# A change to a kernel

A Trainium2 kernel in raw Bass. Each change is traced through the code before it is run; then its result is given, and at the end why.

## The inputs

From the reference program:

~~~python
D_MODEL = 1024
BATCH = 1
SEQ = 512
DEPTH = 1
N_HEADS = 8
HEAD_DIM = 64
ATTN_WIDTH = N_HEADS * HEAD_DIM
KV_RANK = 128
IDX_HEADS = 8
IDX_DIM = 64
TOPK_MAX = 256
Q_BLOCK = 128
CHUNK = 128
GMLP_GROUPS = 4
GMLP_GROUP_DIM = 128
GMLP_WIDTH = GMLP_GROUPS * GMLP_GROUP_DIM
NUM_BUCKETS = 32
MAX_DISTANCE = 128
N_GROUPS = 4
EXPERTS_PER_GROUP = 8
N_EXPERTS = N_GROUPS * EXPERTS_PER_GROUP
TOP_K_INNER = 2
D_FF_EXPERT = 256
EPS = 1e-6
IN_SIZES = (ATTN_WIDTH, KV_RANK, IDX_HEADS * IDX_DIM, IDX_DIM, IDX_HEADS, GMLP_WIDTH, GMLP_WIDTH, D_MODEL, D_MODEL)
IN_COLS = ATTN_WIDTH + KV_RANK + IDX_HEADS * IDX_DIM + IDX_DIM + IDX_HEADS + 2 * GMLP_WIDTH + 2 * D_MODEL
DEPTH_2 = 2
N_HEADS_2 = 16
ATTN_WIDTH_2 = N_HEADS_2 * HEAD_DIM
DILATED_PATTERNS = ((128, 1), (512, 4), (2048, 16))
N_GROUPS_2 = len(DILATED_PATTERNS)
FOX_Q_BLOCK = 128
ROT_DIM = HEAD_DIM // 4
ROPE_THETA = 500000.0
D_FF = -(-8 * D_MODEL // (3 * 256)) * 256
RMS_EPS = 1e-6
NEG_INF = -1e30
def setup_inputs(seed=0):
    out = dict(first_inputs(seed))
    for name, value in second_inputs(seed + 1).items():
        if name != "x":
            out[name + "_2"] = value
    return out
def setup_inputs(seed=0):
    import zlib
    import numpy as np
    out = dict(_drawn_inputs(seed))
    spreads = {}
    factors = {'kv_norm_g': 4.367,
     'ln_v_g': 8.0,
     'ln_v_b': 5.228,
     'b_spatial': 8.0,
     'norm1_g': 3.17,
     'router_expert_b': 2.69,
     'final_norm_g': 4.301,
     'a_norm_2': 8.0,
     'b_norm_2': 6.675,
     'final_norm_2': 7.146,
     'ffn_norm_2': 5.805}
    for name, (base, spread) in spreads.items():
        noise = np.random.default_rng([zlib.crc32(name.encode()), seed]).standard_normal(out[name].shape)
        drawn = base * np.exp(spread * noise) if base else spread * noise
        out[name] = __import__('jax').numpy.asarray(drawn.astype(out[name].dtype))
    for name, factor in factors.items():
        out[name] = (out[name] * factor).astype(out[name].dtype)
    return out
~~~

## The kernel

This version passes the check below. Parts that the changes do not touch are left out, as marked.

~~~python
import concourse.bass as bass
from concourse import mybir
from contextlib import ExitStack
F32 = mybir.dt.float32
F32R = mybir.dt.float32r
I32 = mybir.dt.int32
ALU = mybir.AluOpType
ACT = mybir.ActivationFunctionType
AXX = mybir.AxisListType.X
P = 128
T = 512
NT = T // P
D = 1024
# ... lines 14 to 17 left out
NE = 32
NG = 4
EPG = NE // NG
FE = 256
# ... lines 22 to 29 left out
R = 64
SLOTS = 50
TRIPS = SLOTS // 2 - 1
# ... lines 33 to 43 left out
C_COS = C_SLOT + R
# ... lines 45 to 59 left out
def two_blocks_kernel(nc, a):
# ... lines 61 to 81 left out
    slot_rows = small("slot_rows", [R, SLOTS], I32)
# ... lines 83 to 85 left out
    gather_rows = small("gather_rows", [R, 2], I32)
    scatter_rows = small("scatter_rows", [R, 2], I32)
# ... lines 88 to 142 left out
    both = at("both", AR + 26.75, [P, NT, NE])
# ... lines 144 to 157 left out
    row_hot = at("row_hot", AR + 88, [P, 2 * NT, R])
# ... lines 159 to 163 left out
    xg = at("xg", 29, [R, 2, D])
    xt = at("xt", AR + 24, [P, 2, KD, 2 * R], F32R)
    lower = at("lower", AR + 81, [R, 2 * FE])
    gated = at("gated", AR + 83, [R, 2 * FE])
    sg = at("sg", AR + 85, [R, FE])
    he = at("he", AR + 86, [R, FE])
    het = at("het", AR + 87, [P, 2, R])
    y_out = at("y_out", AR + 88, [R, 2, D])
# ... lines 172 to 209 left out
    bank = [ctx.enter_context(nc.psum_tensor(f"bank{i}", [P, 512], F32)) for i in range(8)]
    G = bank[0:4]
# ... lines 212 to 312 left out
    m_scat0 = sem("m_scat0")
    m_scat1 = sem("m_scat1")
# ... lines 315 to 321 left out
    m_down = sem("m_down")
    m_y = sem("m_y")
# ... lines 324 to 387 left out
    def _(sp):
        def load(n, slot, pieces):
            if not isinstance(n, int) or n >= 2:
# ... lines 391 to 434 left out
        with sp.Fori(0, 4) as i:
# ... lines 436 to 449 left out
        for half in range(2):
            for i in range(2):
                load_wide(B_WOUT + 2 * half + i, a["w_out"][0], 4 * i, 512 * half)
# ... lines 453 to 455 left out
        def slot_of(j):
            return sp.value_load(slot_expert[0:1, bass.ds(j, 1)] if not isinstance(j, int)
# ... lines 458 to 495 left out
        def next_down(j, b):
            e = slot_of(j)
            sp.wait_ge(m_down, j - 1)
            down(w_ring[b], e, m_dn[b])
        sp.wait_ge(rt_tables, 1)
        n_less = sp.value_load(trips[0:1, 1:2], min_val=NE // 2 - 1, max_val=TRIPS - 1)
        n_less2 = sp.value_load(trips[0:1, 2:3], min_val=NE // 2 - 2, max_val=TRIPS - 2)
        next_up(3, 1)
        next_up(4, 0)
        sp.wait_ge(m_down, 1)
        sp.dma_start(gw1[:, :], a["final_norm_g"].partition_broadcast(P)).then_inc(gw1_loaded, 16)
        with sp.Fori(2, n_less) as i:
# ... lines 508 to 511 left out
        next_down(2 * n_less2 + 1, 1)
        next_up(2 * n_less2 + 3, 1)
        next_down(2 * n_less2 + 2, 0)
        next_down(2 * n_less2 + 3, 1)
# ... lines 516 to 542 left out
        def ffn_loads(l):
            w_gu, w_dn = by_k(a["ffn_w_gu_2"][l]), a["ffn_w_down_2"][l]
            for r, chunks in enumerate(FF_ROUNDS):
                n0 = B_FFN[l] + FF_BLOCK[r]
                with sp.Fori(0, chunks // 2) as i:
# ... lines 548 to 553 left out
                for half in range(2):
                    for i in range(2):
                        n = n0 + chunks + 2 * half + i
# ... lines 557 to 559 left out
                        load(n, n % 2, [(dst[:, k:k + kn // 2, :],
                                         src[:, k0 + k:k0 + k + kn // 2, 512 * half:512 * half + 512])
# ... lines 562 to 576 left out
        for kh in range(2):
            for half in range(2):
                load_wide(B_BOUT + 2 * kh + half, a["b_w_out_2"][0], 4 * kh, 512 * half)
# ... lines 580 to 585 left out
    def _(pe):
        def phase_mark():
            pe.drain().then_inc(phase_done, 1)
# ... lines 589 to 627 left out
        def by_rows(n, mov_k, act, k0, kn, outs, free, done, start, stop, order=0):
            block_ready(n)
            wh, wl = weights(n % 2, mov_k)
            for t in range(NT):
                if start and free is not None:
# ... lines 633 to 649 left out
        def tall(n, j0, before=None):
# ... lines 651 to 704 left out
        with pe.Fori(0, 2) as it:
# ... lines 706 to 815 left out
        def rows_out(n0, act, out, free, before=None):
            for half in range(2):
                for kh in range(2):
                    if before and half == 0:
                        before(kh)
                    def wait_free(t):
                        if half:
# ... lines 823 to 825 left out
                    by_rows(n0 + 2 * half + kh, 4, act, 4 * kh, 4, G, wait_free, out, kh == 0, kh == 1)
# ... lines 827 to 844 left out
        for c in range(2 * NT):
            last = pe.matmul(SB[0][0:R, 0:SLOTS], row_hot[:, c, :], slot_hot[:, c, :], start=(c == 0), stop=(c == 2 * NT - 1))
# ... lines 847 to 849 left out
        def rows_come(b, uses):
            pe.wait_ge(m_gath[b], 16 * uses)
        def turn_rows(j, b):
            for k in range(KD):
                last = pe.transpose(TB[b][:, k * R:(k + 1) * R], xg[:, b, k * P:(k + 1) * P], ident[0:R, 0:R])
            last.then_inc(m_turned, 1)
        def turn_he():
            for c in range(2):
                last = pe.transpose(SB[0][:, c * R:(c + 1) * R], he[:, c * P:(c + 1) * P], ident[0:R, 0:R])
            last.then_inc(m_he_turned, 1)
        def up(j, b, before):
            pe.wait_ge(m_xt, j + 1)
            pe.wait_ge(m_high, 2 * j + 2)
            for k in range(KD):
                if k == KD - 1 and before is not None:
                    pe.wait_ge(m_he, before + 1)
                pe.matmul(G[b][:, :], xt[:, b, k, :], up_high[:, b, k, :], start=(k == 0), stop=False)
            if before is not None:
# ... lines 868 to 872 left out
        def down(j, b, uses, come=None):
            pe.wait_ge(m_het, j + 1)
            if isinstance(j, int) and j == 0:
                pe.wait_ge(m_first, 48)
                w = w_first[:, 2, :].rearrange("p (k n) -> p k n", k=2)
            else:
                pe.wait_ge(m_dn[b], 16 * uses)
                w = w_ring[b][:, 2, :].rearrange("p (k n) -> p k n", k=2)
            pe.wait_ge(m_y, j + 1)
            for c in range(2):
                for half in range(2):
                    if come and c + half == 2:
                        come()
                    last = pe.matmul(G[2 + half][0:R, :], het[:, c, :], w[:, c, 512 * half:512 * half + 512],
                                     start=(c == 0), stop=(c == 1))
            last.then_inc(m_down, 1)
        n_trips = pe.value_load(trips[0:1, 0:1], min_val=NE // 2, max_val=TRIPS)
# ... lines 890 to 897 left out
        with pe.Fori(1, n_trips) as i:
# ... lines 899 to 904 left out
        pe.wait_ge(m_he, 2 * n_trips)
        pe.matmul(SB[1][0:R, 0:R], ident[:, 0:R], ident[:, 0:R], start=True, stop=True)
        turn_he()
        down(2 * n_trips - 1, 1, n_trips)
# ... lines 909 to 1015 left out
        def swiglu(l):
            for r, chunks in enumerate(FF_ROUNDS):
# ... lines 1018 to 1053 left out
                with pe.Fori(1, chunks // 2) as i:
                    up(i, False)
                for half in range(2):
                    outs = bank[4:8] if half == 0 else bank[0:4]
                    for i in range(2):
                        n = n0 + chunks + 2 * half + i
                        kn = min(4, chunks - 4 * i)
                        if half == 0:
# ... lines 1062 to 1151 left out
    def _(act):
        def phase_mark():
            act.drain().then_inc(phase_done, 1)
# ... lines 1155 to 1157 left out
        def split_high(n, slot, uses):
            act.wait_ge(raw_loaded[slot], 32 * uses)
            act.activation(w_high[:, slot, :], raw[:, slot, :], ACT.Copy).then_inc(high_done, 1)
# ... lines 1161 to 1173 left out
        def turned_high(dst, scale=None):
# ... lines 1175 to 1177 left out
            kw = {} if scale is None else {"scale": scale}
            act.activation(dst, TB[m % 2][:, :], ACT.Copy, **kw).then_inc(turn_high, 1)
        def turned_norm(g):
            for c in range(KD):
                turned_high(h_high[:, c, :], None if g is None else gcol[:, g, c:c + 1])
# ... lines 1183 to 1204 left out
        for i in range(2):
            for m in range(2):
                take(4 + 2 * i + m, qT[:, 2 * i + m, :], ACT.Copy)
            ahead(B_Q + i)
        chunk[0] += 2
        for i in range(2):
            for m in range(2):
                take(8 + 2 * i + m, qiT[:, 2 * i + m, :], ACT.Copy)
# ... lines 1213 to 1232 left out
        with act.Fori(0, 2) as it:
# ... lines 1234 to 1237 left out
                    act.activation(gates[:, bass.ds(4 * it + 2 * c + m, 1), :],
                                   G[j % 4][:, :].rearrange("p (o n) -> p o n", o=1), ACT.Sigmoid)\
                       .then_inc(in_evac, 1)
                n = B_GATES + c
                split_high(None, n % 2, (n + 2) // 2 + 1 + it)
        act.wait_ge(ln_var, 1)
        act.activation(rms[:, :], msq[:, :], ACT.Sqrt).then_inc(ln_root, 1)
        for m in range(4):
            act.wait_ge(kv_out, m + 1)
            act.activation(KT[:, m, :], G[m][:, :], ACT.Copy).then_inc(kv_copied, 1)
        phase_end(1)
        for t in range(NT):
            act.wait_ge(kv_out, 5 + t)
            act.activation(V[:, t, :], G[t][:, :], ACT.Copy).then_inc(kv_copied, 1)
        def attend(base, sc_, pt_, deep, empty, plan, blocks):
            def copy(u):
                k = (u // HH + 1) * P
                act.wait_ge(at_turned, base + u + 1)
                act.activation(pt_[:, u % deep, 0:k], T3[u % deep][:, 0:k], ACT.Copy).then_inc(at_copied, 1)
            def unit(u):
                k = (u // HH + 1) * P
                act.wait_ge(at_max, base + u + 1)
                act.activation(sc_[:, u % 3, 0:k], sc_[:, u % 3, 0:k], ACT.Exp, bias=nmx[:, u:u + 1],
                               accum_out=rsum[:, u:u + 1]).then_inc(at_prob, 1)
                if u:
                    copy(u - 1)
            u = 0
            for i, after in enumerate(plan):
                unit(u)
                empty(i)
                unit(u + 1)
                blocks(i)
                for u in range(u + 2, u + after):
                    unit(u)
                u = sum(plan[:i + 1])
            while u < NT * HH:
                unit(u)
                u += 1
            copy(NT * HH - 1)
        def take_gate(i):
            act.wait_ge(in_out, 28 + i + 1)
            act.activation(gates[:, 8 + i, :], G[2 + i % 2][:, :], ACT.Copy).then_inc(in_evac, 1)
        def gate_blocks(i):
            if i % 2:
                ahead(B_GATES + 4 + i // 2)
        attend(0, sc, PT, 2, take_gate, GATE_UNITS, gate_blocks)
        act.wait_ge(in_evac, 32)
        for i in range(0, 8, 4):
            act.activation(gates[:, 8 + i:12 + i, :], gates[:, 8 + i:12 + i, :], ACT.Sigmoid)
        for m in range(4):
            turned_high(h_high[:, m, :])
        phase_end(2)
        for b in range(4):
            act.wait_ge(pj_out, 4 * (b + 1))
            ahead(B_PROJ + b)
            if b % 2:
                for m in range(4):
                    c = 4 * (b // 2) + m
                    act.wait_ge(pj_sum, c + 1)
                    act.activation(merged_high[:, c, :], gates[:, c, :], ACT.Copy).then_inc(pj_high, 1)
        phase_mark()
        def rows_ahead(n0, out, free, r, more=True):
            for half in range(2):
                half_read()
                if more or half == 0:
                    ahead(n0 + 2 * half)
                if half == 0:
                    act.wait_ge(out, 4)
                    ahead(n0 + 1)
            for t in range(NT):
                norm_tile(NT * r + t, t, free, NT + t + 1)
            if more:
                act.wait_ge(out, 8)
                ahead(n0 + 3)
        rows_ahead(B_WOUT, wo_out, wo_free, 1, False)
        phase_end(4)
        act.wait_ge(rt_loaded, 64)
        act.activation(rt_split[:, :, 0:36], rt_raw[:, :, :], ACT.Copy).then_inc(rt_high_done, 1)
        turned_norm(None)
        act.wait_ge(rt_exp_in, 1)
# ... lines 1318 to 1323 stand in the diff
               .then_inc(m_het, 1)
        def up_part(ring, b, q):
            act.activation(up_high[:, b, :, FE * q:FE * q + FE], ring[:, q, :].rearrange("p (k n) -> p k n", k=KD),
                           ACT.Copy).then_inc(m_high, 1)
        def up_next(j, b, uses, q):
            act.wait_ge(m_up[b][q], 16 * uses)
            if q == 0 and (not isinstance(j, int) or j >= 2):
                act.wait_ge(m_gu, j - 1)
            up_part(w_ring[b], b, q)
        def rows_high(j, b):
            act.wait_ge(m_turned, j + 1)
            if not isinstance(j, int) or j >= 2:
                act.wait_ge(m_gu, j - 1)
            act.activation(xt[:, b, :, 0:R], TB[b][:, :].rearrange("p (k n) -> p k n", k=KD), ACT.Copy)\
               .then_inc(m_xt_high, 1)
        def gate(j, b):
            act.wait_ge(m_gu, j + 1)
            if not isinstance(j, int) or j >= 1:
                act.wait_ge(m_gated, 2 * j)
            act.activation(lower[:, :], G[b][R:2 * R, :], ACT.Copy).then_inc(m_lower, 1)
            act.wait_ge(m_gated, 2 * j + 1)
            act.activation(sg[:, :], gated[:, 0:FE], ACT.Silu).then_inc(m_silu, 1)
        act.wait_ge(m_first, 48)
        for q in range(2):
            up_part(w_first, 0, q)
        for q in range(2):
            up_next(1, 1, 1, q)
# ... lines 1351 to 1373 stand in the diff
        for i, (second, t) in enumerate(TWO_NORMS):
            if second:
                norm_tile(2 * NT + i, t, nm_rows, 2 * NT + TWO_NORMS.index((0, t)) + 1)
            else:
                norm_tile(2 * NT + i, t, y_summed, t + 1)
        phase_end(7)
        turned_norm(2)
        phase_mark()
        def empty_group(v, i):
            kind, t = divmod(i, NT)
            n, m = B_DIL + (3 * v + kind) * 2, 12 * v + i
            if t == NT - 1:
                half_read()
                ahead(n)
            act.wait_ge(dl_out, m + 1)
            dst = dV[:, v % 2, t, :] if kind == 2 else qk[:, 4 * kind + t, :]
            act.activation(dst, G[2 + m % 2][:, :], ACT.Copy).then_inc(dl_evac, 1)
        def next_block(v, i):
            if i % NT == NT - 1:
                ahead(B_DIL + (3 * v + i // NT) * 2 + 1)
        for i in range(12):
            empty_group(0, i)
            next_block(0, i)
        unit0 = 32
        for v in range(6):
            g = v % 3
            chunk[0] += 8
            hu = 2 if g == 0 else 4
            w = T // hu
            per_tile = HH // hu
            units = NT * per_tile
            def copy(u):
                act.wait_ge(at_turned, unit0 + u + 1)
                act.activation(dPT[:, u % 3, :], TB[u % 2][:, :], ACT.Copy).then_inc(at_copied, 1)
            def unit(u):
                act.wait_ge(at_max, unit0 + u + 1)
                for e in range(hu):
                    col = HH * (u // per_tile) + first_head(u % per_tile, hu) + 2 * e
                    last = act.activation(dsc[:, u % 3, e * w:(e + 1) * w], dsc[:, u % 3, e * w:(e + 1) * w],
                                          ACT.Exp, bias=nmx[:, col:col + 1], accum_out=rsum[:, col:col + 1])
                last.then_inc(at_prob, 1)
                if u:
                    copy(u - 1)
            u = 0
            if v < 5:
                for i in range(12):
                    for c in range(max(units_after(v)[i], 1)):
                        if units_after(v)[i]:
                            unit(u)
                            u += 1
                        if c == 0:
                            empty_group(v + 1, i)
                        if c == min(1, units_after(v)[i] - 1) or units_after(v)[i] == 0:
                            next_block(v + 1, i)
            while u < units:
                unit(u)
                u += 1
            copy(units - 1)
            act.wait_ge(at_prob, unit0 + units)
            if v:
                act.wait_ge(dl_lse_stored, 16 * v)
            act.activation(lse[:, :, :], rsum[:, :].rearrange("p (t h) -> p t h", h=HH), ACT.Ln).then_inc(dl_ln, 1)
            unit0 += units
        phase_end(9)
        act.wait_ge(mg_exp_in, 1)
        act.activation(lse3[:, :, :, :], lse3[:, :, :, :], ACT.Exp).then_inc(mg_exp, 1)
        for c in range(KD):
            turned_high(h_high[:, c, :])
        rows_ahead(B_AOUT, ao_out, ao_free, 4)
        phase_end(10)
        def swiglu(l):
            for r, chunks in enumerate(FF_ROUNDS):
                n0 = B_FFN[l] + FF_BLOCK[r]
                f0 = 22 * l + FF_CHUNK[r]
                with act.Fori(0, chunks // 2) as i:
                    for c in range(2):
                        f = f0 + c + 2 * i
                        act.wait_ge(ff_out, f + 1)
                        act.activation(silu[:, c, :], G[2 * c][:, :], ACT.Silu).then_inc(ff_silu, 1)
                        split_high(None, (n0 + c) % 2, (n0 + c + 2) // 2 + 1 + i)
                        act.wait_ge(ff_mul, f + 1)
                        act.activation(act_high[:, bass.ds(c + 2 * i, 1), :],
                                       gu[:, c, :].rearrange("p (o n) -> p o n", o=1), ACT.Copy).then_inc(ff_high, 1)
                for half in range(2):
                    n = n0 + chunks + 2 * half
                    half_read()
                    ahead(n)
                    if r == 2 and half:
                        for t in range(NT):
                            norm_tile(NT * (5 + 2 * l) + t, t, ff_down_free, (3 * l + r) * 8 + 4 + t + 1)
                    act.wait_ge(ff_down_out, (3 * l + r) * 8 + 4 * (half + 1))
# ... lines 1465 to 1469 left out
        act.activation(fw_split[:, :, 0:16], fw_raw[:, :, :], ACT.Copy).then_inc(fo_high, 1)
# ... lines 1471 to 1475 left out
        def empty_fox(hf, i):
# ... lines 1477 to 1483 left out
            if kind == 0:
                act.activation(dst, G[2 + j % 2][:, :], ACT.Copy, scale=SCALE).then_inc(fo_evac, 1)
            else:
                act.activation(dst, G[2 + j % 2][:, :], ACT.Copy).then_inc(fo_evac, 1)
# ... lines 1488 to 1517 left out
    def _(dve):
        def phase_mark():
            dve.drain().then_inc(phase_done, 1)
# ... lines 1521 to 1536 left out
        def turned_low(dst, high, scale=None):
# ... lines 1538 to 1541 left out
            if scale is None:
# ... lines 1543 to 1552 left out
        def norm_tile(q, t, dst, wide=None, turned=False):
# ... lines 1554 to 1557 left out
            if wide is None:
# ... lines 1559 to 1569 left out
        def turned_norm(g):
            for c in range(KD):
                turned_low(h_low[:, c, :], h_high[:, c, :], None if g is None else gcol[:, g, c:c + 1])
# ... lines 1573 to 1715 left out
        def onto_x(out, free, r, wide=None):
            for half in range(2):
                for t in range(NT):
                    dve.wait_ge(out, 4 * half + t + 1)
                    x = X[:, t, 512 * half:512 * half + 512]
                    add(x, G[t][:, :], x).then_inc(free, 1)
                    if half:
                        norm_tile(NT * r + t, t, xn, wide, wide is not None)
# ... lines 1724 to 1777 left out
                              in1=up_high[:, b, :, FE * q:FE * q + FE].bitcast(F32),
                              op=ALU.subtract).then_inc(m_low, 1)
        for q in range(2):
            dve.wait_ge(m_high, q + 1)
            up_part(w_first, 0, q)
        dve.wait_ge(rows_stored, 32)
        dve.wait_ge(rt_cum, 1)
        dve.tensor_copy(cum[:, :, :], SB[0][:, 0:NT * NE].rearrange("p (t e) -> p t e", e=NE))
        step(dve.tensor_copy(cnt[:, :], SB[1][:, 0:NE]))
        step(dve.tensor_scalar(ntile[:, :], cnt[:, :], float(R), None, ALU.is_gt))
        for q in range(2, T // R):
            step(dve.scalar_tensor_tensor(out=ntile[:, :], in0=cnt[:, :], scalar=float(q * R), in1=ntile[:, :],
                                          op0=ALU.is_gt, op1=ALU.add))
        step(dve.tensor_copy(scan[:, 0, :], ntile[:, :]))
        w, cur = 1, 0
        while w < NE:
            dve.tensor_copy(scan[:, 1 - cur, 0:w], scan[:, cur, 0:w])
            step(add(scan[:, 1 - cur, w:NE], scan[:, cur, w:NE], scan[:, cur, 0:NE - w]))
            w, cur = 2 * w, 1 - cur
        ends, starts = scan[:, cur, :], scan[:, 1 - cur, :]
        step(sub(starts, ends, ntile[:, :]))
        slots = cst[:, C_SLOT:C_SLOT + NE]
        step(dve.scalar_tensor_tensor(out=starts, in0=starts, scalar=float(NE - 1), in1=slots,
                                      op0=ALU.add, op1=ALU.subtract))
        over, cut, own = rv[:, 0:2, :], rv[:, 3:5, :], rv[:, 6:8, :]
        for k in range(2):
            step(mul(r2[:, :, :], pick[:, k, :, :], cum[:, :, :]))
            step(reduce(posf[:, k, :], r2[:, :, :], ALU.add))
            step(mul(r2[:, :, :], pick[:, k, :, :], starts.unsqueeze(1).broadcast_to([P, NT, NE])))
            step(reduce(rv[:, k, :], r2[:, :, :], ALU.add))
            step(mul(r2[:, :, :], pick[:, k, :, :], slots.unsqueeze(1).broadcast_to([P, NT, NE])))
            step(reduce(rv[:, 6 + k, :], r2[:, :, :], ALU.add))
        step(dve.tensor_scalar(cut, posf[:, :, :], float(R), None, ALU.is_ge))
        step(mul(over, over, cut))
        for q in range(2, T // R):
            step(dve.scalar_tensor_tensor(out=cut, in0=posf[:, :, :], scalar=float(q * R), in1=cut,
                                          op0=ALU.is_ge, op1=ALU.add))
        step(dve.scalar_tensor_tensor(out=row_of[:, :, :], in0=cut, scalar=float(-R), in1=posf[:, :, :],
                                      op0=ALU.mult, op1=ALU.add))
        step(add(posf[:, :, :], own, over))
        step(add(posf[:, :, :], posf[:, :, :], cut))
        dve.wait_ge(vec_loaded, 16 * 8)
        step(dve.tensor_scalar(id_less[:, :], ids[:, :], float(-OOB), None, ALU.add))
        for c in range(2 * NT):
            dve.tensor_scalar(row_hot[:, c, :], cst[:, C_SLOT:C_SLOT + R], row_of[:, c // NT, c % NT:c % NT + 1],
                              id_less[:, c:c + 1], ALU.is_equal, ALU.mult)
        dve.tensor_tensor(out=slot_hot[:, :, :],
                          in0=cst[:, C_SLOT:C_SLOT + SLOTS].unsqueeze(1).broadcast_to([P, 2 * NT, SLOTS]),
                          in1=posf[:, :, :].rearrange("p k t -> p (k t)").unsqueeze(2).broadcast_to([P, 2 * NT, SLOTS]),
                          op=ALU.is_equal).then_inc(rt_hot, 1)
        step(dve.tensor_tensor(out=slotf[:, :, :], in0=ends[0:1, :].unsqueeze(1).broadcast_to([1, SLOTS - NE, NE]),
                               in1=cst[0:1, C_SLOT:C_SLOT + SLOTS - NE].unsqueeze(2).broadcast_to([1, SLOTS - NE, NE]),
                               op=ALU.is_le))
        dve.wait_ge(rt_list, 1)
        dve.tensor_scalar(slot_rows[:, :], SB[0][0:R, 0:SLOTS], float(OOB), None, ALU.add).then_inc(rt_slots, 1)
        dve.tensor_copy(slote[:, 0:NE], cst[0:1, C_SLOT:C_SLOT + NE])
        step(reduce(slote[:, NE:SLOTS], slotf[:, :, :], ALU.add))
        step(dve.tensor_scalar(slot_expert[:, :], slote[:, :], float(NE - 1), None, ALU.min))
        step(dve.tensor_scalar(cnt[0:1, 0:1], ends[0:1, NE - 1:NE], float(NE), None, ALU.add))
        step(dve.tensor_scalar(slote[:, 0:TRIPS], cst[0:1, C_SLOT:C_SLOT + 2 * TRIPS:2], cnt[0:1, 0:1], None,
                               ALU.is_lt))
        step(reduce(posf[0:1, 0, 0:1], slote[:, 0:TRIPS], ALU.add))
        step(dve.tensor_scalar(posf[0:1, 0, 1:2], posf[0:1, 0, 0:1], -1.0, None, ALU.add))
        step(dve.tensor_scalar(posf[0:1, 0, 2:3], posf[0:1, 0, 0:1], -2.0, None, ALU.add))
        dve.tensor_copy(trips[:, 0:3], posf[0:1, 0, 0:3]).then_inc(rt_tables, 1)
        phase_end(5)
        m_scat = [m_scat0, m_scat1]
        m_gath = [m_gath0, m_gath1]
        def rows(j, b):
            dve.wait_ge(m_xt_high, j + 1)
            sub(xt[:, b, :, R:2 * R], TB[b][:, :].rearrange("p (k n) -> p k n", k=KD),
                xt[:, b, :, 0:R].bitcast(F32)).then_inc(m_xt, 1)
        def inner(j, b):
            dve.wait_ge(m_lower, j + 1)
            for q in range(2):
                half = slice(FE * q, FE * q + FE)
                add(gated[:, half], lower[:, half], G[b][0:R, half]).then_inc(m_gated, 1)
            dve.wait_ge(m_silu, j + 1)
            dve.wait_ge(m_gated, 2 * j + 2)
            mul(he[:, :], sg[:, :], gated[:, FE:2 * FE]).then_inc(m_he, 1)
# ... lines 1858 to 1896 stand in the diff
            dve.wait_ge(m_gath[b], 16 * n_trips + 16)
            dve.tensor_copy(xg[:, b, 0:1], G[2][0:R, 0:1])
        phase_end(6)
        dve.wait_ge(gw1_loaded, 16)
        def combine(t):
            dve.wait_ge(tile_loaded[t], 48)
            step(dve.scalar_tensor_tensor(out=X[:, t, :], in0=y_in[:, 0, t, :], scalar=gate_w[:, 0, t:t + 1],
                                          in1=X[:, t, :], op0=ALU.mult, op1=ALU.add))
            dve.scalar_tensor_tensor(out=X[:, t, :], in0=y_in[:, 1, t, :], scalar=gate_w[:, 1, t:t + 1],
                                     in1=X[:, t, :], op0=ALU.mult, op1=ALU.add).then_inc(y_summed, 1)
        combine(0)
        for i, (second, t) in enumerate(TWO_NORMS):
            if second:
                norm_tile(2 * NT + i, t, xn)
            else:
                if t + 1 < NT:
                    combine(t + 1)
                dve.wait_ge(y_summed, t + 1)
                norm_tile(2 * NT + i, t, X, gw1)
        phase_end(7)
        turned_norm(2)
        phase_mark()
        stored = [dl_stored0, dl_stored1]
        def rotate(v):
            order = min(v % 3, 1)
            dve.wait_ge(dl_evac, 12 * v + 8)
            qv = qk[:, :, :].rearrange("p a (h d) -> p a h d", h=HH)
            x1, x2 = qv[:, :, :, 0:8], qv[:, :, :, 8:16]
            cos = cst[:, C_COS + 64 * order:C_COS + 64 * order + 64].rearrange("p (a f) -> p a f", f=8)\
                .unsqueeze(2).broadcast_to([P, 8, 8, 8])
            sin = cst[:, C_SIN + 64 * order:C_SIN + 64 * order + 64].rearrange("p (a f) -> p a f", f=8)\
                .unsqueeze(2).broadcast_to([P, 8, 8, 8])
            mul(rot[:, 0], x1, cos)
            mul(rot[:, 1], x2, sin)
            mul(rot[:, 2], x2, cos)
            step(mul(rot[:, 3], x1, sin))
            sub(x1, rot[:, 0], rot[:, 1])
            add(x2, rot[:, 2], rot[:, 3]).then_inc(dl_rot, 1)
        rotate(0)
        unit0 = 32
        for v in range(6):
            g = v % 3
            for m in range(8):
                src = turned_chunk()
                dst = dqT[:, m, :] if m < 4 else dkT[:, m - 4, :]
                dve.tensor_copy(dst, src[:, :]).then_inc(turn_free, 1)
            hu = 2 if g == 0 else 4
            w = T // hu
            per_tile = HH // hu
            units = NT * per_tile
            def tile_end(t):
                dve.wait_ge(at_out, NT * (v + 1) + t + 1)
                step(dve.reciprocal(rinv[:, HH * t:HH * t + HH], rsum[:, HH * t:HH * t + HH]))
                if g and v > 1:
                    dve.wait_ge(stored[t % 2], 32 * (v - (v + 2) // 3))
                out = o_st[:, t, :] if g else xn[:, t, HALF * (v // 3):HALF * (v // 3) + HALF]
                mul(out.rearrange("p (h d) -> p h d", h=HH),
                    G[t % 2][:, :].rearrange("p (h d) -> p h d", h=HH),
                    rinv[:, HH * t:HH * t + HH].unsqueeze(2).broadcast_to([P, HH, DH])).then_inc(at_done, 1)
            for u in range(units):
                t = u // per_tile
                if g == 0:
                    m0 = C_CAUSAL + 3 * P if t else C_NONE
                else:
                    m0 = C_CAUSAL + 3 * P if g == 1 else C_CLASS
                dve.wait_ge(at_scores, unit0 + u + 1)
                if u >= 3:
                    dve.wait_ge(at_turned, unit0 + u - 2)
                view = dsc[:, u % 3, :].rearrange("p (e w) -> p e w", e=hu)
                dve.scalar_tensor_tensor(out=view, in0=SB[u % 2][:, :].rearrange("p (e w) -> p e w", e=hu),
                                         scalar=SCALE, in1=cst[:, m0:m0 + w].unsqueeze(1).broadcast_to([P, hu, w]),
                                         op0=ALU.mult, op1=ALU.add).then_inc(at_read, 1)
                dve.wait_ge(at_read, unit0 + u + 1)
                c0 = HH * t + first_head(u % per_tile, hu)
                cols = slice(c0, c0 + 2 * hu - 1, 2)
                step(dve.tensor_reduce(out=mx[:, cols], in_=view, axis=AXX, op=ALU.max))
                dve.tensor_scalar(nmx[:, cols], mx[:, cols], -1.0, None, ALU.mult)\
                   .then_inc(at_max, 1)
                if u % per_tile == 1 and t:
                    tile_end(t - 1)
# ... lines 1977 to 2011 left out
        def swiglu(l):
            for r, chunks in enumerate(FF_ROUNDS):
                f0 = 22 * l + FF_CHUNK[r]
                with dve.Fori(0, chunks // 2) as i:
# ... lines 2016 to 2022 left out
                for half in range(2):
                    outs = bank[4:8] if half == 0 else bank[0:4]
                    for t in range(NT):
                        dve.wait_ge(ff_down_out, (3 * l + r) * 8 + 4 * half + t + 1)
                        x = X[:, t, 512 * half:512 * half + 512]
                        add(x, outs[t][:, :], x).then_inc(ff_down_free, 1)
                        if r == 2 and half:
# ... lines 2030 to 2092 left out
    def _(pool):
# ... lines 2094 to 2097 left out
        def split_pairs(n0, pairs):
            with pool.Fori(0, pairs) as i:
# ... lines 2100 to 2106 left out
        m_scat = [m_scat0, m_scat1]
        pool.wait_ge(rt_slots, 1)
        pool.wait_ge(rows_stored, 32)
        def column(j):
            return slot_rows[:, j:j + 1] if isinstance(j, int) else slot_rows[:, bass.ds(j, 1)]
# ... lines 2112 to 2117 left out
        def scatter(j, b, copies):
            pool.tensor_copy(scatter_rows[:, b:b + 1], column(j)).then_inc(m_idx, 1)
            pool.wait_ge(m_idx, copies)
            pool.indirect_dma_start(out=d_y, out_offset=bass.IndirectOffsetOnAxis(ap=scatter_rows[:, b:b + 1], axis=0),
                                    in_=y_out[:, b, :], in_offset=None,
                                    bounds_check=2 * T - 1 + j, oob_is_err=False).then_inc(m_scat[b], 16)
        def step(j, b, first=False):
            pool.wait_ge(m_turned, j + 1)
            gather(j + 2, b, 2 * j + (4 if first else 3))
            if not first:
                pool.wait_ge(m_y, j + 1)
# ... lines 2129 to 2132 left out
        n_trips = pool.value_load(trips[0:1, 0:1], min_val=NE // 2, max_val=TRIPS)
        step(0, 0, True)
        step(1, 1)
        with pool.Fori(1, n_trips) as i:
            step(2 * i, 0)
            step(2 * i + 1, 1)
        pool.wait_ge(m_y, 2 * n_trips + 1)
        scatter(2 * n_trips - 1, 1, 4 * n_trips + 3)
# ... lines 2141 to 2167 left out
def _tables():
# ... lines 2169 to 2184 left out
    tab[:, C_SLOT:C_SLOT + R] = np.arange(R)
# ... lines 2186 to 2215 left out
~~~

## The check

Each version is built for the chip and then run in the instruction-level simulator with its race detector on. The run must end, and the outputs must be finite and agree with the reference within bounds. A version can fail by a data race, a semaphore race, a deadlock, NaN or inf, wrong values, a read of memory that it has not written, or a refusal by the build. The simulator fills memory that was never written with NaN and refuses most reads of bytes that still belong to an earlier tile. The race detector takes semaphore waits and drains, with what follows from them, as order. Queue order serves between TensorE's matmuls and transposes, except in the row-tile case below; on another engine it does not order a compute instruction's write after an earlier compute instruction's read, whatever the distance. It also counts as data races, when nothing orders them, two engines on one PSUM bank and 32-partition quadrant, reads included; two matmuls from different row tiles of one tiling mode into one bank and quadrant; and two Pool instructions in which different Q7 cores both read or both write the same 16 partitions, the cores being counted from each operand's start partition. A wait on an engine's compute instruction covers its earlier compute instructions. Most reads of SBUF or PSUM bytes last written under another tensor's name are refused, padding included.

## Change 1, to the kernel above

~~~diff
--- before.py
+++ after.py
@@ -1318,6 +1318,7 @@
         act.activation(el[:, :, 0:NG], el[:, :, 0:NG], ACT.Exp).then_inc(rt_exp, 1)
         act.wait_ge(rt_e2_in, 1)
         act.activation(rv[:, 5, :], rv[:, 5, :], ACT.Exp).then_inc(rt_e2, 1)
+        m_scat = [m_scat0, m_scat1]
         def turned_he(j):
             act.wait_ge(m_he_turned, j + 1)
             act.activation(het[:, :, :], SB[0][:, 0:2 * R].rearrange("p (c n) -> p c n", c=2), ACT.Copy)\
@@ -1351,23 +1352,38 @@
         phase_end(5)
         n_less = act.value_load(trips[0:1, 1:2], min_val=NE // 2 - 1, max_val=TRIPS - 1)
         n_less2 = act.value_load(trips[0:1, 2:3], min_val=NE // 2 - 2, max_val=TRIPS - 2)
-        def period(j, b, uses):
+        def out(j, b, i):
+            act.wait_ge(m_down, j + 1)
+            if not isinstance(i, int) or i:
+                act.wait_ge(m_scat[b], 16 * i)
+            for half in range(2):
+                last = act.activation(y_out[:, b, 512 * half:512 * half + 512], G[2 + half][0:R, :], ACT.Copy)
+            last.then_inc(m_y, 1)
+        def period(j, b, uses, i=None):
             gate(j - 1, 1 - b)
+            if i is not None:
+                out(j - 2, b, i)
             up_next(j + 1, 1 - b, uses, 0)
             rows_high(j + 1, 1 - b)
             turned_he(j - 1)
             up_next(j + 1, 1 - b, uses, 1)
+        act.drain().then_inc(m_y, 1)
         rows_high(0, 0)
         rows_high(1, 1)
         period(1, 1, 1)
-        with act.Fori(1, n_less) as i:
-            period(2 * i, 0, i + 1)
-            period(2 * i + 1, 1, i + 1)
-        period(2 * n_less2 + 2, 0, n_less2 + 2)
+        period(2, 0, 2, 0)
+        period(3, 1, 2, 0)
+        with act.Fori(2, n_less) as i:
+            period(2 * i, 0, i + 1, i - 1)
+            period(2 * i + 1, 1, i + 1, i - 1)
+        period(2 * n_less2 + 2, 0, n_less2 + 2, n_less2)
         gate(2 * n_less2 + 2, 0)
         turned_he(2 * n_less2 + 2)
+        out(2 * n_less2 + 1, 1, n_less2)
         gate(2 * n_less2 + 3, 1)
         turned_he(2 * n_less2 + 3)
+        out(2 * n_less2 + 2, 0, n_less)
+        out(2 * n_less2 + 3, 1, n_less)
         phase_end(6)
         split_high(B_DIL, B_DIL % 2, B_DIL // 2 + 1)
         split_high(B_DIL + 1, (B_DIL + 1) % 2, (B_DIL + 1) // 2 + 1)
@@ -1858,39 +1874,26 @@
         def up_next(j, b, q):
             dve.wait_ge(m_high, 2 * j + q + 1)
             up_part(w_ring[b], b, q)
-        def out(j, b, i):
-            dve.wait_ge(m_down, j + 1)
-            if not isinstance(i, int) or i:
-                dve.wait_ge(m_scat[b], 16 * i)
-            dve.tensor_copy(y_out[:, b, 0:512], G[2][0:R, :])
-            dve.tensor_copy(y_out[:, b, 512:1024], G[3][0:R, :]).then_inc(m_y, 1)
-        def period(j, b, i=None):
+        def period(j, b):
             inner(j - 1, 1 - b)
-            if i is not None:
-                out(j - 2, b, i)
             up_next(j + 1, 1 - b, 0)
             rows(j + 1, 1 - b)
             up_next(j + 1, 1 - b, 1)
         n_trips = dve.value_load(trips[0:1, 0:1], min_val=NE // 2, max_val=TRIPS)
         n_less = dve.value_load(trips[0:1, 1:2], min_val=NE // 2 - 1, max_val=TRIPS - 1)
         n_less2 = dve.value_load(trips[0:1, 2:3], min_val=NE // 2 - 2, max_val=TRIPS - 2)
-        dve.drain().then_inc(m_y, 1)
         up_next(1, 1, 0)
         up_next(1, 1, 1)
         rows(0, 0)
         rows(1, 1)
         period(1, 1)
-        period(2, 0, 0)
-        period(3, 1, 0)
-        with dve.Fori(2, n_less) as i:
-            period(2 * i, 0, i - 1)
-            period(2 * i + 1, 1, i - 1)
-        period(2 * n_less2 + 2, 0, n_less2)
+        with dve.Fori(1, n_less) as i:
+            period(2 * i, 0)
+            period(2 * i + 1, 1)
+        period(2 * n_less2 + 2, 0)
         inner(2 * n_less2 + 2, 0)
-        out(2 * n_less2 + 1, 1, n_less2)
         inner(2 * n_less2 + 3, 1)
-        out(2 * n_less2 + 2, 0, n_less)
-        out(2 * n_less2 + 3, 1, n_less)
+        dve.wait_ge(m_y, 2 * n_trips + 1)
         for b in range(2):
             dve.wait_ge(m_scat[b], 16 * n_trips)
             dve.tensor_copy(y_out[:, b, 0:1], G[2][0:R, 0:1])
~~~

### Trace

1. The hunks in order.
- ACT head: adds the name `m_scat = [m_scat0, m_scat1]`.
- ACT body: adds `out(j, b, i)` (reads `G[2]`, `G[3]`, writes `y_out`, waits `m_down` and `m_scat[b]`, increments `m_y`). `period` gains `i` and calls `out(j - 2, b, i)` after `gate`. `act.drain().then_inc(m_y, 1)` is added, trips 2 and 3 are peeled, the loop starts at 2, and the tail gains three `out` calls.
- DVE body: loses `out`, the `m_y` drain and the peel; its loop starts at 1. It gains `dve.wait_ge(m_y, 2 * n_trips + 1)` before the closing copies.

2. Operands. `act.activation(y_out[:, b, 512 * half:...], G[2 + half][0:R, :], ACT.Copy)` reads 64 partitions of one 2 KiB PSUM bank from partition 0 and writes fp32 SBUF. ScalarE may read PSUM by the Trainium skill's PSUM page, and its activation page says copy sits in every table set. Both halves are F32 on each side. `m_scat` is bound before `out` runs. Legal.

3. Count of `m_y`, with n = `n_trips`, `n_less` = n-1, `n_less2` = n-2. The drain gives 1. Peeled periods 2 and 3 give `out(0)` and `out(1)`. The loop i = 2..n-2 gives 2(n-3) more, ending at `out(2n-5)`. `period(2n-2)` gives `out(2n-4)`; the tail gives 2n-3, 2n-2, 2n-1. Sum: 1 + 2 + 2n-6 + 1 + 3 = 2n+1. Pool's last wait and the new DVE wait both ask 2n+1. The smallest n is 16, so the loop is never empty. All increments now come from ACT, in order, so no second source can meet a wait.

4. Values of the `m_scat` wait. `out(0)` and `out(1)` pass i = 0 and skip it. At i = 2, `period(4, 0, 3, 1)` runs `out(2, 0, 1)`: 16, after scatter 0. Middle, i = 7: `out(12, 0, 6)`; scatters 0, 2, ..., 10 are six. Last: `out(2n-4, 0, n-2)` follows scatters 0..2n-6, which is n-2; `out(2n-3, 1, n-2)` follows 1..2n-5, n-2; `out(2n-2, 0, n-1)` and `out(2n-1, 1, n-1)` follow n-1 each. Each is the full count of the earlier users of that half. The next scatter on a half starts only after the `m_y` of this `out`, so two DMAs never fill one `m_scat[b]` together.

5. Did peeling alter the weight-load counts? Old trip i = 1 gave `period(2, 0, 2)` and `period(3, 1, 2)`; the peeled calls pass 2 and 2. With plain integers `up_next(3, 1, 2, 0)` takes `j >= 2` and waits `m_gu` for 2, `rows_high(3, 1)` likewise, and `gate(1, 1)` waits `m_gated` for 2. Same waits as in the loop form.

6. Can ACT block on itself in `out(j - 2)`? It waits `m_down` for j-1, so PE must finish `down(j-2)`. That needs `m_het` j-1 (`turned_he(j-2)`, in period j-1, earlier), `m_y` j-1 (`out(j-3)`, period j-1, earlier), and `m_dn`. PE lines 899 to 904 are left out. Even if `up(j, before=j-1)` stood ahead of `down(j-2)`, it needs `up_next(j)` and `rows_high(j)` from period j-1, and `m_he` j, which follows `gate(j-1)`; that gate is issued before `out`. DVE's `inner(j-1)` also needs only that gate. No cycle there.

7. Loads and gathers. SP's `next_down(j-2)` waits `m_down` for j-3, satisfied by `down(j-4)`. The lines holding `next_up`'s waits are left out; SP's printed tail puts `next_up(k+2)` directly after `next_down(k)`, so `next_up(j-1)` precedes `next_down(j-2)` and its ring half was last used for j-3, split in period j-4. Pool gathers j+1 in `step(j-1)`, reached after `step(j-2)` has waited `m_y` for j-1, which is `out(j-3)`. All are behind ACT's position.

8. The tail. `out(2n-3)` comes after `gate(2n-2)` and `turned_he(2n-2)`. The latter needs `turn_he(2n-2)` inside `up(2n-1)`, fed by period 2n-2. `down(2n-2)` asks `m_y` 2n-1, given by `out(2n-3)`, before `gate(2n-1)`. PE's printed tail `pe.wait_ge(m_he, 2 * n_trips)`, `turn_he()`, `down(2n-1)` then needs `gate(2n-1)` and `turned_he(2n-1)`, both issued before `out(2n-2)`. `down(2n-1)` asks `m_y` 2n, which is `out(2n-2)`, and `out(2n-1)` comes last. It drains.

9. First use of banks `G[2]`, `G[3]`. The DVE drain is gone; could an older DVE read of these banks race with `down(0)`? `down(0)` waits `m_het` 1, set by ACT after `m_he_turned` 1, which PE gives after `m_he` 1, which DVE gives in `inner(0)`. A wait on that DVE instruction covers its earlier ones. Later, `pe.wait_ge(m_y, j + 1)` holds PE off until ACT has read the previous product.

10. First use of `y_out` bytes. `row_hot` also stands at `AR + 88`. DVE writes it before `rt_hot`, PE reads it in the list matmul, and `down(0)` is later on PE; ACT waits `m_down` 1 first. The overlay is ordered. On later uses, the scatter's read of `y_out` is closed by the `m_scat` wait, and that chain also orders ACT's own earlier write of the same half. The scatter reads only after Pool's `m_y` wait.

11. Did DVE lean on the removed waits for its own write-after-read pairs? `gated` is read by `mul` in `inner(j-1)` and written by `inner(j)`. `inner(j)` waits `m_lower` j+1, from `gate(j)`, after `m_gu` j+1, whose `up(j)` waited `m_he` j. Ordered without `out`. `he` is read by `turn_he(j-1)`, issued within `up(j)` by the printed `before` branch, though its body is left out; no order there ran through DVE's `out`. `xt` is guarded by `m_gu` through `rows_high` and `m_xt_high`. `lower` and `sg` on ACT are guarded by `m_gated`.

12. DVE's closing copies read `G[2]` and write `y_out`. Without the old calls DVE has no direct `m_down` wait. The new `m_y` wait at 2n+1 follows ACT's last reads, which followed `down(2n-1)`: the bank's last write is ordered and ACT and DVE do not share the bank. `m_scat[b]` at 16n covers the last scatters before the write. ACT's own accesses also lie before its `phase_end(6)`. Later PE work on these banks stands partly in lines left out.

13. Weighing: no fault is found. Counts close at 2n+1, no wait circle appears, and the values are the same fp32 copies by another engine. The riskiest new access is ACT's write of `y_out` against the scatter still reading it, closed by `act.wait_ge(m_scat[b], 16 * i)`; next is the lost DVE drain, closed by the `m_he` to `m_het` chain. The forecast is a pass, with some doubt left for unprinted PE lines.

Verdict before the run: it passes the check (chance of passing: 90 in 100).

### Result

The version passed the check. It also gave the right result on a Trainium2 chip.

## Why change 1 passed

A near version failed with a data race:

~~~text
PsumBankConflict: PSUM bank conflict (core 0): DVE READ(bank2) and the earlier PE WRITE(bank2) both use PSUM bank 2, partitions 0-31, and nothing orders them: the earlier instruction is PE instruction #2768 and engine DVE is only synchronized with PE instructions through #2767.
Prior Instruction I-3180 :  PE Matmult wait:S[m_y]>=R[PE_tmp_3169] out=[dt.float32@bank2_set:[[512, 64], [1, 512]]] in=[dt.float32@w_ring1_137_set+4096:[[6144, 128], [1, 512]], dt.float32@het_146_set:[[128, 128], [1, 64]]] start_tensor_calc=True stop_tensor_calc=False tile_size=(128, 64) tile_position=(0, 0) 
[cut]
~~~

From that version to this one:

~~~diff
--- before.py
+++ after.py
@@ -1894,4 +1894,5 @@
         inner(2 * n_less2 + 2, 0)
         inner(2 * n_less2 + 3, 1)
+        dve.wait_ge(m_y, 2 * n_trips + 1)
         for b in range(2):
             dve.wait_ge(m_scat[b], 16 * n_trips)
~~~

The easiest break is DVE's closing `dve.tensor_copy(y_out[:, b, 0:1], G[2][0:R, 0:1])`. DVE used to run `out` itself, so its own `m_down` waits put this read after the last `down`. With `out` moved to ACT, those waits leave DVE.

The remaining wait is too weak for b = 0. `m_scat0` at `16 * n_trips` covers the scatter of product 2n-2 (n = `n_trips`), which needs `m_y` at 2n. ACT reaches 2n after `turned_he(2 * n_less2 + 3)`, thus after the last `turn_he()`, but before `down(2 * n_trips - 1, 1, n_trips)` has run.

The near version lacks only `dve.wait_ge(m_y, 2 * n_trips + 1)`. Its message fits that gap: a PE write to bank2 with `w_ring1`, waiting on `m_y`, first of its group, is #2768, and DVE is ordered only through #2767. The pair is likely this copy and the first matmul of the last `down`. The checker's rule on two engines in one bank and quadrant, reads included, decides.

The added wait closes it. One drain plus 2n calls of `out` make 2n+1, and ACT's last increment follows `m_down` 2n.

The rest holds: ACT waits `m_scat[b]` for 16 times the earlier scatters of that half, and PE waits `m_y` before overwriting the banks.

The trace in hindsight. The deciding step was 12, which saw that DVE lost its direct `m_down` wait and that `m_y` at 2n+1 replaces it; step 3 supplies the count. No step that the verdict rests on is found false; step 1 says "trips 2 and 3" where the code peels periods 2 and 3, which are the one trip i = 1, as step 5 has it. Step 13 ranked the `y_out` rewrite and the lost DVE drain highest, while the near run broke at the bank read of step 12. Step 12 did not work out that `m_scat0` alone falls one product short.

Steps 6, 7 and 11 leaned partly on left-out PE and SP lines, step 10 on an overlay map only partly printed, step 12 on later PE work not printed. The pass settles those doubts for the simulator's run.

To carry over. When work moves from one engine to another, list the waits that leave with it and check every later access by the old engine to the same PSUM banks. A wait for a DMA of the previous product does not cover the matmul that writes the next one.
